# A change to a kernel

A Trainium2 kernel in raw Bass. Each change is traced through the code before it is run; then its result is given, and at the end why.

## The inputs

From the reference program:

~~~python
D_MODEL = 1024
BATCH = 1
SEQ = 256
DEPTH = 2
GRID_W = 64
CTX_LEN = 256
D_INNER = 2 * D_MODEL
SSD_WIDTH = D_INNER // 2
SSD_HEAD_DIM = 64
SSD_HEADS = SSD_WIDTH // SSD_HEAD_DIM
SSD_GROUPS = 2
SSD_STATE = 128
SSD_TAPS = 5
SSD_CHUNK = 128
CONF_WIDTH = D_INNER // 4
CONF_TAPS = 31
SC_WIDTH = D_INNER // 4
SC_TAPS = 3
D_FF = 2816
N_MOD = 9
MACARON_WEIGHT = 0.5
EPS = 1e-6
GN = SSD_GROUPS * SSD_STATE
XBC_WIDTH = SSD_WIDTH + 2 * GN
SSD_IN = XBC_WIDTH + 2 * SSD_HEADS
IN_WIDTH = SSD_IN + SSD_WIDTH + 2 * CONF_WIDTH + 3 * SC_WIDTH
kernel_name = "hybrid_ssd_conformer_shortconv_dit_block"
_drawn_inputs = setup_inputs
def setup_inputs(seed: int = 0) -> dict:
    key = jax.random.key(seed)
    ks = iter(jax.random.split(key, 32))
    nrm = lambda shape, s: jax.random.normal(next(ks), shape, jnp.float32) * s
    L = DEPTH
    dt0 = jnp.exp(jax.random.uniform(next(ks), (L, 2, SSD_HEADS), jnp.float32, np.log(1e-3), np.log(1e-1)))
    return {
        'x': nrm((BATCH, SEQ, D_MODEL), 1.0),
        'c': nrm((BATCH, D_MODEL), 1.0),
        'ctx': nrm((BATCH, CTX_LEN, D_MODEL), 1.0),
        'c_ctx': nrm((D_MODEL,), 1.0),
        'w_mod': nrm((L, D_MODEL, N_MOD * D_MODEL), D_MODEL ** -0.5),
        'b_mod': nrm((L, N_MOD * D_MODEL), 0.02),
        'norm_pre': 1.0 + nrm((L, 3, D_MODEL), 0.05),
        'norm_post': 1.0 + nrm((L, 3, D_MODEL), 0.05),
        'ffn_w_gate': nrm((L, 2, D_MODEL, D_FF), D_MODEL ** -0.5),
        'ffn_w_up': nrm((L, 2, D_MODEL, D_FF), D_MODEL ** -0.5),
        'ffn_w_down': nrm((L, 2, D_FF, D_MODEL), D_FF ** -0.5),
        'w_in': nrm((L, D_MODEL, IN_WIDTH), D_MODEL ** -0.5),
        'ssd_conv_w': nrm((L, SSD_TAPS, XBC_WIDTH), SSD_TAPS ** -0.5),
        'ssd_conv_b': nrm((L, XBC_WIDTH), 0.02),
        'ssd_dt_bias': dt0 + jnp.log(-jnp.expm1(-dt0)),
        'ssd_a_log': jnp.log(jax.random.uniform(next(ks), (L, 2, SSD_HEADS), jnp.float32, 1.0, 16.0)),
        'ssd_d': 1.0 + nrm((L, SSD_HEADS), 0.1),
        'ssd_norm': 1.0 + nrm((L, SSD_WIDTH), 0.05),
        'conf_conv_w': nrm((L, CONF_TAPS, CONF_WIDTH), CONF_TAPS ** -0.5),
        'conf_conv_b': nrm((L, CONF_WIDTH), 0.02),
        'conf_ln_g': 1.0 + nrm((L, CONF_WIDTH), 0.05),
        'conf_ln_b': nrm((L, CONF_WIDTH), 0.02),
        'sc_conv_w': nrm((L, SC_TAPS, SC_WIDTH), SC_TAPS ** -0.5),
        'sc_conv_b': nrm((L, SC_WIDTH), 0.02),
        'w_out': nrm((L, D_INNER, D_MODEL), D_INNER ** -0.5),
    }
def setup_inputs(seed=0):
    import zlib
    import numpy as np
    out = dict(_drawn_inputs(seed))
    spreads = {}
    factors = {'ssd_conv_b': 7.398,
     'ssd_d': 6.263,
     'ssd_norm': 3.129,
     'conf_conv_b': 8.0,
     'conf_ln_g': 5.852,
     'conf_ln_b': 35.163,
     'sc_conv_b': 7.854,
     'ctx': 4.19}
    for name, (base, spread) in spreads.items():
        noise = np.random.default_rng([zlib.crc32(name.encode()), seed]).standard_normal(out[name].shape)
        drawn = base * np.exp(spread * noise) if base else spread * noise
        out[name] = jnp.asarray(drawn.astype(out[name].dtype))
    for name, factor in factors.items():
        out[name] = (out[name] * factor).astype(out[name].dtype)
    return out
~~~

## The kernel

This version passes the check below. Parts that the changes do not touch are left out, as marked.

~~~python
from contextlib import ExitStack
import concourse.bass as bass
from concourse import mybir
F32 = mybir.dt.float32
F32R = mybir.dt.float32r
BF16 = mybir.dt.bfloat16
ALU = mybir.AluOpType
ACT = mybir.ActivationFunctionType
P = 128
CTX = 256
TOK = 512
TT = TOK // P
# ... lines 13 to 17 left out
class Signal:
    def __init__(self, sem):
        self.sem, self.base, self.count = sem, 0, 0
    def inc(self, n=1):
        self.count += n
        return self.sem
    def at(self, k):
        return k + self.base if not isinstance(k, int) or k > 0 else self.base
    def landed(self, k):
        return 16 * k + self.base
    def own(self, but=0):
        return self.count - but
class Kern:
    def end_phase(self, split_ahead=True):
        for s in self.signals:
            s.base = s.count
# ... lines 34 to 51 stand in the diff
    return w[k0 * P:(k0 + kn) * P, bass.ds(c0, 2 * P)].rearrange("(k p) n -> p k n", p=P)
def load_panel(K, sp, slot, src, kn):
    sp.dma_start(K.raw[:, slot, 0:kn, :], src).then_inc(K.raw_full[slot].inc(16), 16)
# ... lines 55 to 57 left out
    ins = K.nc.scalar.activation(K.wh[:, half, 0:kn, :], K.raw[:, slot, 0:kn, half * P:half * P + P],
                                 ACT.Copy)
# ... lines 60 to 62 left out
    ins = K.nc.vector.tensor_tensor(K.wl[:, half, 0:kn, :], K.raw[:, slot, 0:kn, half * P:half * P + P],
                                    r32(K.wh[:, half, 0:kn, :]), ALU.subtract)
# ... lines 65 to 68 left out
    for half in range(2):
        ins = K.nc.scalar.activation(K.wh[:, half, :, :], K.raw[:, 0, :, half * P:half * P + P], ACT.Copy)
        ins.then_inc(K.hi_done.inc(), 1)
def split_ahead_dve(K, dve):
    for half in range(2):
        dve.wait_ge(K.hi_done.sem, K.hi_done.own(1 - half))
        ins = K.nc.vector.tensor_tensor(K.wl[:, half, :, :], K.raw[:, 0, :, half * P:half * P + P],
                                        r32(K.wh[:, half, :, :]), ALU.subtract)
        ins.then_inc(K.lo_done.inc(), 1)
def product_half(K, pe, bank, half, kn, xh, xl, tok, first, last, nth, ready=None, after_k=None):
    t0, tn = tok
# ... lines 80 to 86 left out
        ins = K.nc.tensor.matmul(bank[:, 0:tn], K.wl[:, half, k, :], h, start=False, stop=last and k == kn - 1)
# ... lines 88 to 91 left out
    t0, tn = tok
# ... lines 93 to 95 left out
        for half, k in ((0, step), (1, step - behind)):
# ... lines 97 to 105 left out
def load_mod(K, sp, w_mod, q, panel):
    sp.wait_ge(K.mod_lo.sem, K.mod_lo.at(2 * panel))
    sp.dma_start(K.raw_mod[:, :, :], panel_src(w_mod, 0, 8, P * q)).then_inc(K.mod_full.inc(16), 16)
def mod_hi(K, act, h, parity, panel):
    act.wait_ge(K.mod_full.sem, K.mod_full.landed(panel + 1))
    act.wait_ge(K.mod_mm.sem, K.mod_mm.at(h))
    ins = K.nc.scalar.activation(K.mod_split[:, 0], K.raw_mod[:, :, parity * P:parity * P + P], ACT.Copy)
    ins.then_inc(K.mod_hi_done.inc(), 1)
def mod_lo(K, dve, h, parity):
    dve.wait_ge(K.mod_hi_done.sem, K.mod_hi_done.at(h + 1))
# ... lines 116 to 149 stand in the diff
    for t in range(tok[1] // P):
        ins = K.nc.tensor.matmul(K.bank[5][:, t:t + 1], src[:, t * P:t * P + P], K.ones[:, 0:1],
                                 start=j == 0 and t == 0, stop=j == n - 1, skip_group_check=True)
    ins.then_inc(K.stat_done.inc(), 1)
def rstd_dve(K, dve, tok, width, stats, nth):
    n = tok[1] // P
    dve.wait_ge(K.stat_done.sem, K.stat_done.at(stats))
    ins = K.nc.vector.tensor_scalar(K.ms[:, 0:n], K.bank[5][:, 0:n], 1.0 / width, EPS, ALU.mult, ALU.add)
    ins.then_inc(K.dve_step.inc(), 1)
    dve.wait_ge(K.dve_step.sem, K.dve_step.own())
    K.nc.vector.reciprocal(K.ms[:, 0:n], K.ms[:, 0:n]).then_inc(K.ms_ready.inc(), 1)
    dve.wait_ge(K.rstd_ready.sem, K.rstd_ready.at(nth))
    ins = K.nc.vector.tensor_tensor(
        K.diag[:, 0:n, :], K.ident[:, :].unsqueeze(1).to_broadcast([P, n, P]),
        K.rstd[:, 0:n].unsqueeze(2).to_broadcast([P, n, P]), ALU.mult)
# ... lines 165 to 172 left out
    ins = K.nc.tensor.matmul(K.bank[6][:, 0:n], K.ones[:, :],
                             K.diag[:, 0:n // P, :].rearrange("p t n -> p (t n)"), start=True, stop=True)
    ins.then_inc(K.rb_ready.inc(), 1)
def next_rms_act(K, act, tok, stats, nth):
    t0, tn = tok
# ... lines 178 to 180 left out
        ins = K.nc.scalar.activation(K.sq[:, j % 2, 0:tn], K.res[:, j, t0:t0 + tn], ACT.Square)
# ... lines 182 to 189 left out
def prenorm_act(K, act, layer, which, tok, un_buf, uh):
    t0, tn = tok
    for j in range(8):
        un = un_buf[:, j % 2, :]
        act.wait_ge(K.un_ready.sem, K.un_ready.at(j + 1))
        for s in range(2):
            if s * CTX >= t0:
                a = s * CTX - t0
                ins = K.nc.scalar.activation(un[:, a:a + CTX], un[:, a:a + CTX], ACT.Identity, scale=K.gain[:, j, s:s + 1],
                                             bias=K.mod[:, layer, 24 * which + j, s:s + 1])
# ... lines 200 to 202 left out
def prenorm_dve(K, dve, layer, which, tok, un_buf, uh, ul):
    t0, tn = tok
# ... lines 205 to 207 left out
        ins = nc.vector.tensor_tensor(un_buf[:, j % 2, 0:tn], K.res[:, j, t0:t0 + tn], K.bank[6][:, 0:tn], ALU.mult)
# ... lines 209 to 211 left out
    dve.wait_ge(K.dve_step.sem, K.dve_step.own())
    g = K.par[:, layer, 0, 72 + 8 * which:80 + 8 * which].unsqueeze(2).to_broadcast([P, 8, 2])
    nc.vector.tensor_tensor(K.gain[:, :, :], K.gain[:, :, :], g, ALU.mult).then_inc(K.dve_step.inc(), 1)
    dve.wait_ge(K.dve_step.sem, K.dve_step.own())
    normed(0)
    for j in range(8):
# ... lines 218 to 220 left out
        ins = nc.vector.tensor_tensor(ul[:, j, t0:t0 + tn], un_buf[:, j % 2, 0:tn], r32(uh[:, j, t0:t0 + tn]), ALU.subtract)
        ins.then_inc(K.ul_ready.inc(), 1)
# ... lines 223 to 228 stand in the diff
    nc.vector.tensor_tensor(K.pgain[:, :, :], K.pgain[:, :, :], g, ALU.mult).then_inc(K.pgain_ready.inc(), 1)
def post_tile_act(K, act, bank, j, tok, y, stats):
    t0, tn = tok
    if stats + j >= 2:
        act.wait_ge(K.stat_done.sem, K.stat_done.at(stats + j - 1))
# ... lines 234 to 240 left out
def residual_dve(K, dve, tok, y, stats, nth, norm_follows):
    t0, tn = tok
# ... lines 243 to 245 left out
    def add(tiles):
# ... lines 247 to 267 left out
    t0, tn = tok
    for j in range(POOL_TILES):
        pool.wait_ge(K.yr_ready.sem, K.yr_ready.at(j + 1))
        ins = K.nc.gpsimd.tensor_tensor(K.res[:, j, t0:t0 + tn], K.res[:, j, t0:t0 + tn], y[:, j, 0:tn], ALU.add)
        ins.then_inc(K.res_ready.inc(), 1)
def residual_rms_act(K, act, tok, y, nth):
    t0, tn = tok
# ... lines 275 to 279 left out
        ins = K.nc.scalar.activation(y[:, j, 0:tn], K.res[:, j, t0:t0 + tn], ACT.Square)
# ... lines 281 to 285 left out
def residual_rms_pe(K, pe, tok, y, nth):
    for i in range(4):
        pe.wait_ge(K.pair_ready.sem, K.pair_ready.at(i + 1))
        for t in range(tok[1] // P):
            ins = K.nc.tensor.matmul(K.bank[5][:, t:t + 1], y[:, 2 * i, t * P:t * P + P], K.ones[:, 0:1],
                                     start=i == 0 and t == 0, stop=i == 3, skip_group_check=True)
# ... lines 292 to 304 stand in the diff
        self.last = [p == max(q for q in range(len(order)) if order[q][0] == order[p][0]) for p in range(len(order))]
    def src(self, p):
        pair, part = self.order[p]
        return panel_src(self.w, self.kstart[part], self.parts[part], 2 * P * pair), self.parts[part]
    def sp(self, sp, following):
        K = self.K
# ... lines 311 to 321 left out
    def pe(self, pe, bank_free, before, ready):
        K, n = self.K, 0
        for p, (pair, part) in enumerate(self.order):
            k0 = self.kstart[part]
            for half in range(2):
# ... lines 327 to 332 left out
                product_half(K, pe, K.bank[2 * (pair % 2) + half], half, self.parts[part], lambda k: self.xh(k0 + k),
                             lambda k: self.xl(k0 + k), self.xtok, self.first[p], self.last[p], self.halves + n,
# ... lines 335 to 348 stand in the diff
        if self.norm_follows:
            residual_rms_pe(K, pe, self.tok, self.y, self.norms + 1)
    def act(self, act, skip=0):
        K = self.K
        for n in range(2 * self.n_panels + 2):
# ... lines 354 to 360 stand in the diff
            if n >= 2 and self.last[p - 1]:
                j = 2 * self.order[p - 1][0] + half
                act.wait_ge(K.half_done.sem, K.half_done.at(self.halves + n - 1))
# ... lines 364 to 368 left out
    def dve(self, dve, skip=0):
        K = self.K
        for n in range(2 * self.n_panels + 2):
            p, half, h = n // 2, n % 2, self.mod_h + n
            if skip <= n < 2 * self.n_panels:
# ... lines 374 to 392 stand in the diff
    w_gate, w_up, w_down = K.w_gate[layer, ff], K.w_up[layer, ff], K.w_down[layer, ff]
    w_mod = K.w_mod[mod_layer] if mod_layer is not None else None
    t0, tn = tok
    FT = K.d_ff // P
    pairs = FT // 2
    with ExitStack() as mem:
        tag = f"{layer}{which}"
# ... lines 400 to 415 stand in the diff
        def _(sp):
            def next_panels(i, gate, up):
                sp.wait_ge(K.lo_done.sem, K.lo_done.at(4 * i + 2))
                load_panel(K, sp, 0, *gate)
                if mods_loop:
                    load_mod(K, sp, w_mod, mod_q + 4 * i + 2, 2 * i + 1)
                sp.wait_ge(K.lo_done.sem, K.lo_done.at(4 * i + 4))
# ... lines 423 to 429 stand in the diff
            next_panels(pairs - 1, out.src(0), out.src(1))
            out.sp(sp, following)
        @block.tensor
        def _(pe):
            def trip(i, first):
                for half in range(4):
# ... lines 436 to 439 left out
                    elif not (first and half == 1):
# ... lines 441 to 451 stand in the diff
                pe.wait_ge(read.sem, read.at(FT))
            def hidden_there(n):
                if n in (0, 4):
                    pe.wait_ge(K.hl_done.sem, K.hl_done.at(16 if n == 0 else FT))
# ... lines 456 to 458 left out
            residual_pool(K, pool, tok, y)
# ... lines 460 to 468 stand in the diff
                act.wait_ge(K.prod_done.sem, K.prod_done.at(2 * i + j - 1))
                nc.scalar.activation(sil[:, j, 0:tn], K.bank[j][:, 0:tn], ACT.Silu).then_inc(K.silu_done.inc(), 1)
            def mod(i, n):
                if mods_loop:
                    mod_hi(K, act, 4 * i + n, n % 2, 2 * i + n // 2)
            def trip(i, first, last):
                if not first:
# ... lines 476 to 482 stand in the diff
                weight_hi(K, act, i, 1, 1, 8, 4 * i + 3)
                mod(i, 2)
                silu(i, 1)
                if not last:
                    weight_hi(K, act, i + 1, 0, 0, 8, 4 * i + 4)
# ... lines 488 to 500 stand in the diff
            prenorm_dve(K, dve, layer, which, tok, sil, uh, ul)
# ... lines 502 to 528 stand in the diff
                mod(i, 2, first)
                if not last:
                    weight_lo(K, dve, 0, 0, 8, 4 * i + 4)
                else:
# ... lines 533 to 547 stand in the diff
class ScanPlan:
    def __init__(self, last):
        self.seqs = (0, 1)
        self.with_y = {0: not last, 1: True}
        self.states = {0: [(0, 0), (1, 0), (1, 1), (0, 1)], 1: [(0, 0), (1, 1)]}
    @staticmethod
    def prev(seq, c, d):
        first = c == 0 if d == 0 else c == 1
# ... lines 556 to 572 left out
NH = len(HALVES)
# ... lines 574 to 590 left out
def mix_in(K, M, layer, last, following):
# ... lines 592 to 596 left out
    with ExitStack() as mem:
        def sb(name, shape, dt=F32):
            return mem.enter_context(nc.sbuf_tensor(f"{name}_{layer}", shape, dt))
# ... lines 600 to 605 left out
        with ExitStack() as early:
            def sb_early(name, shape, dt=F32):
                return early.enter_context(nc.sbuf_tensor(f"{name}_{layer}", shape, dt))
# ... lines 609 to 634 left out
        par = K.par[:, layer]
# ... lines 636 to 639 left out
        def _(sp):
            src = K.w_in[layer][:, DT0:DT0 + 32].rearrange("(k p) n -> p k n", p=P)
            sp.dma_start(wdt[:, :, :], src).then_inc(K.dtw_in.inc(16), 16)
            for p in range(NH // 2):
                panel = w_in_panel(K, layer, p + 2) if p + 2 < NH // 2 else following[p + 2 - NH // 2]
# ... lines 645 to 1150 left out
def mix_out(K, M, layer, last, following):
    nc = K.nc
    tok = LATENT if last else FULL
    t0, tn = tok
    with ExitStack() as mem:
        def sb(name, shape, dt=F32):
            return mem.enter_context(nc.sbuf_tensor(f"{name}_{layer}", shape, dt))
# ... lines 1158 to 1164 stand in the diff
        @block.sync
        def _(sp):
# ... lines 1167 to 1199 left out
        def _(dve):
            def normed(j):
                z = M.xbc[:, j, t0:t0 + tn]
                nc.vector.tensor_tensor(z, z, K.bank[6][:, 0:tn], ALU.mult).then_inc(K.yn_ready.inc(), 1)
            for i in range(8):
# ... lines 1205 to 1211 stand in the diff
            dve.wait_ge(K.rb_ready.sem, K.rb_ready.at(1))
            normed(0)
# ... lines 1214 to 1225 left out
def mixer(K, layer, last, following):
    nc = K.nc
    M = Kern()
    with ExitStack() as mem:
        def sb(name, shape, dt=F32):
            return mem.enter_context(nc.sbuf_tensor(f"{name}_{layer}", shape, dt))
# ... lines 1232 to 1237 left out
PACKS = 3
def param_rows(K, layer):
    I = K.inputs
    rows = lambda ap: ap.rearrange("(a p) -> a p", p=P)
# ... lines 1242 to 1255 left out
PACK_ROWS = (120, 124, 108)
def opening(K, following):
    nc, I = K.nc, K.inputs
    L = K.layers
    with ExitStack() as mem:
        xt = mem.enter_context(nc.sbuf_tensor("xt", [P, TT, 8 * P], F32))
        pr = mem.enter_context(nc.sbuf_tensor("pr", [P, L * PACKS, P], F32))
# ... lines 1263 to 1268 stand in the diff
            panel = K.raw[:, h // 2] if h < 4 else stage[:, h // 2 - 2]
            return panel[:, :, h % 2 * P:h % 2 * P + P]
        @block.sync
        def _(sp):
            sp.dma_start(cr[0:8, :], I["c_ctx"].rearrange("(a p) -> a p", p=P)).then_inc(K.cond_in.inc(16), 16)
            sp.dma_start(cr[8:16, :], I["c"][0].rearrange("(a p) -> a p", p=P)).then_inc(K.cond_in.inc(16), 16)
            for pack, row, src in param_rows(K, 0)[1::2]:
                sp.dma_start(pr[row:row + src.shape[0], pack, :], src).then_inc(K.params_in.inc(16), 16)
# ... lines 1277 to 1285 left out
            for layer in range(L):
                row = I["ssd_d"][layer].rearrange("(o h) -> o h", o=1).to_broadcast([P, 16])
                sp.dma_start(K.dload[:, layer, :], row).then_inc(K.small_in.inc(16), 16)
                for src, dst in ((I["ssd_dt_bias"], K.dtb), (I["ssd_a_log"], K.alog)):
                    row = src[layer].rearrange("(o d) h -> o (d h)", o=1).to_broadcast([P, 32])
# ... lines 1291 to 1295 left out
        def _(pool):
            def select(out, pattern, base, mult, op, fill, after):
                pool.wait_ge(K.const_step.sem, after)
                return nc.gpsimd.affine_select(out=out, in_=out, compare_op=op, fill=fill, base=base,
                                               pattern=pattern, channel_multiplier=mult)
            nc.gpsimd.memset(K.ones[:, :], 1.0).then_inc(K.const_step.inc(), 1)
            nc.gpsimd.memset(K.ident[:, :], 0.0).then_inc(K.const_step.inc(), 1)
            nc.gpsimd.memset(K.tri[:, 0, :], 1.0).then_inc(K.const_step.inc(), 1)
            nc.gpsimd.memset(K.tri[:, 1, :], 1.0).then_inc(K.const_step.inc(), 1)
            nc.gpsimd.memset(K.mask[:, 0, :], 0.0).then_inc(K.const_step.inc(), 1)
# ... lines 1306 to 1318 stand in the diff
        @block.tensor
        def _(pe):
            def params(layer):
                for n in range(PACKS):
                    rows = PACK_ROWS[n]
# ... lines 1324 to 1326 left out
                    if at >= 2:
                        pe.wait_ge(K.turned.sem, K.turned.at(at))
                    ins = nc.tensor.transpose(K.bank[1 + at % 2][:, 0:rows], pr[0:rows, at, :], K.ident[0:rows, 0:rows])
# ... lines 1330 to 1339 stand in the diff
            params(0)
            pe.wait_ge(K.cond_ready.sem, K.cond_ready.at(1))
            mods(0)
            pe.wait_ge(K.x_in.sem, K.x_in.at(16 * TT))
            for j in range(8):
                if j >= 4:
                    pe.wait_ge(K.res_ready.sem, K.res_ready.at(j - 3))
                elif j == 0:
                    pe.wait_ge(K.turned.sem, K.turned.at(1 + PACKS))
# ... lines 1349 to 1351 left out
            next_rms_pe(K, pe, FULL, 0, 1)
            pe.wait_ge(K.params_late.sem, K.params_late.at(16 * (L - 1) * len(param_rows(K, 0))))
# ... lines 1354 to 1360 stand in the diff
                for n in range(PACKS):
                    rows, at = PACK_ROWS[n], layer * PACKS + n
                    act.wait_ge(K.turn.sem, K.turn.at(2 + at + (8 if layer else 0)))
                    ins = nc.scalar.activation(K.par[:, layer, n, 0:rows], K.bank[1 + at % 2][:, 0:rows], ACT.Copy)
                    ins.then_inc(K.turned.inc(), 1)
            def mods(first):
                for h in range(first, first + 8):
                    full = K.raw_full[h // 2] if h < 4 else K.stage_full[h // 2 - 2]
                    act.wait_ge(full.sem, full.landed(1))
                    act.wait_ge(K.mod_mm.sem, K.mod_mm.at(h - 3))
                    ins = nc.scalar.activation(split[:, h % 4, 0], raw_mod(h), ACT.Copy)
                    ins.then_inc(K.mod_hi_done.inc(), 1)
            for pack, row, src in param_rows(K, 0)[0::2]:
                act.dma_start(pr[row:row + src.shape[0], pack, :], src).then_inc(K.params_in.inc(16), 16)
# ... lines 1375 to 1385 stand in the diff
            for j in range(8):
                act.wait_ge(K.turn.sem, K.turn.at(2 + PACKS + j))
                nc.scalar.activation(K.res[:, j, :], K.bank[j % 4][:, :], ACT.Copy).then_inc(K.res_ready.inc(), 1)
# ... lines 1389 to 1391 left out
            mods(8)
            split_ahead_act(K, act)
# ... lines 1394 to 1400 stand in the diff
            for h in range(16):
                if h == 8:
                    next_rms_dve(K, dve, FULL, 0, 1)
# ... lines 1404 to 1417 stand in the diff
                d = K.dload[h, :, :].rearrange("p l (j two) -> p l two j", two=2)[:, :, half, :]
                nc.vector.tensor_copy(K.dskip[h, :, :], d).then_inc(K.small_seen.inc(), 1)
    K.end_phase()
def closing(K):
    nc = K.nc
    with ExitStack() as mem:
        ot = mem.enter_context(nc.sbuf_tensor("ot", [P, 2, 8 * P], F32))
        block = mem.enter_context(nc.Block(no_gpsimd_drain=True))
        @block.tensor
        def _(pe):
            pe.wait_ge(K.res_ready.sem, K.res_ready.own())
# ... lines 1429 to 1448 left out
def hybrid_block(nc, inputs, out):
    K = Kern()
    K.nc, K.inputs, K.out = nc, inputs, out
    K.layers = inputs["w_mod"].shape[0]
    K.d_ff = inputs["ffn_w_gate"].shape[3]
    K.w_mod, K.w_gate, K.w_up, K.w_down = (inputs[n] for n in ("w_mod", "ffn_w_gate", "ffn_w_up", "ffn_w_down"))
    K.w_in, K.w_out = inputs["w_in"], inputs["w_out"]
    assert inputs["w_mod"].shape[1] == 8 * P and K.d_ff % (2 * P) == 0 and 16 * P < K.d_ff <= 24 * P
    L = K.layers
    with ExitStack() as ctx:
        def sb(name, shape, dt=F32):
            return ctx.enter_context(nc.sbuf_tensor(name, shape, dt))
        K.signals = []
        def signal(name):
            K.signals.append(Signal(ctx.enter_context(nc.semaphore(name))))
            return K.signals[-1]
        K.a_exp = signal("a_exp")
        K.act_read = signal("act_read")
        K.act_step = signal("act_step")
        K.b_ready = signal("b_ready")
        K.b_turned = signal("b_turned")
        K.cb_mm = signal("cb_mm")
        K.cb_ready = signal("cb_ready")
        K.cent_ready = signal("cent_ready")
        K.cond_in = signal("cond_in")
        K.cond_ready = signal("cond_ready")
        K.const_step = signal("const_step")
        K.conv_done = signal("conv_done")
        K.cum_read = signal("cum_read")
        K.cum_ready = signal("cum_ready")
        K.decay_ready = signal("decay_ready")
        K.diag_ready = signal("diag_ready")
        K.diff_ready = signal("diff_ready")
        K.dt_abs = signal("dt_abs")
        K.dt_exp = signal("dt_exp")
        K.dt_ln = signal("dt_ln")
        K.dt_out = signal("dt_out")
        K.dt_raw = signal("dt_raw")
        K.dt_ready = signal("dt_ready")
        K.dt_u = signal("dt_u")
        K.dtw_hi = signal("dtw_hi")
        K.dtw_in = signal("dtw_in")
        K.dtw_ready = signal("dtw_ready")
        K.dve_read = signal("dve_read")
        K.dve_step = signal("dve_step")
        K.e_ready = signal("e_ready")
        K.g_ready = signal("g_ready")
        K.half_done = signal("half_done")
        K.hh_done = signal("hh_done")
        K.hi_done = signal("hi_done")
        K.hl_done = signal("hl_done")
        K.ln_ready = signal("ln_ready")
        K.lo_done = signal("lo_done")
        K.m_ready = signal("m_ready")
        K.mean_ready = signal("mean_ready")
        K.mod_evac = signal("mod_evac")
        K.mod_fold = signal("mod_fold")
        K.mod_hi_done = signal("mod_hi_done")
        K.mod_lo = signal("mod_lo")
        K.mod_mm = signal("mod_mm")
        K.mod_row = signal("mod_row")
        K.mod_row_hi = signal("mod_row_hi")
        K.ms_ready = signal("ms_ready")
        K.off_mm = signal("off_mm")
        K.off_used = signal("off_used")
        K.pads_zero = signal("pads_zero")
        K.params_in = signal("params_in")
        K.params_late = signal("params_late")
        K.pgain_ready = signal("pgain_ready")
        K.prod_done = signal("prod_done")
        K.rb_ready = signal("rb_ready")
        K.res_ready = signal("res_ready")
        K.res_tail = signal("res_tail")
        K.yr_ready = signal("yr_ready")
        K.square_ready = signal("square_ready")
        K.pair_ready = signal("pair_ready")
        K.rstd_ready = signal("rstd_ready")
        K.silu_done = signal("silu_done")
        K.small_in = signal("small_in")
        K.small_seen = signal("small_seen")
        K.sq_ready = signal("sq_ready")
# ... lines 1530 to 1560 left out
        K.sq = sb("sq", [P, 2, TOK])
        K.diag = K.sq[:, 0, :].rearrange("p (t n) -> p t n", n=P)
# ... lines 1563 to 1571 stand in the diff
        K.identb = sb("identb", [P, P], BF16)
# ... lines 1573 to 1605 left out
~~~

## The check

Each version is built for the chip and then run in the instruction-level simulator with its race detector on. The run must end, and the outputs must be finite and agree with the reference within bounds. A version can fail by a data race, a semaphore race, a deadlock, NaN or inf, wrong values, a read of memory that it has not written, or a refusal by the build. The simulator fills memory that was never written with NaN and refuses most reads of bytes that still belong to an earlier tile.

## Change 1, to the kernel above

~~~diff
--- before.py
+++ after.py
@@ -34,18 +34,6 @@
         if split_ahead:
             for s in (self.hi_done, self.lo_done):
                 s.base -= 2
-    def loop(self, eng, first, end):
-        return CountedLoop(self, eng, first, end)
-class CountedLoop:
-    def __init__(self, K, eng, first, end):
-        self.K, self.trips, self.fori = K, end - first, eng.Fori(first, end)
-    def __enter__(self):
-        self.before = [s.count for s in self.K.signals]
-        return self.fori.__enter__()
-    def __exit__(self, *exc):
-        for s, b in zip(self.K.signals, self.before):
-            s.count += (s.count - b) * (self.trips - 1)
-        return self.fori.__exit__(*exc)
 def r32(ap):
     return ap.bitcast(F32)
 def panel_src(w, k0, kn, c0):
@@ -116,34 +104,42 @@
     ins = K.nc.vector.tensor_tensor(K.mod_split[:, 1], K.raw_mod[:, :, parity * P:parity * P + P],
                                     r32(K.mod_split[:, 0]), ALU.subtract)
     ins.then_inc(K.mod_lo.inc(), 1)
-def mod_mm(K, pe, h, parity, panel, split):
+COND_AT = P - 4
+def mod_mm(K, pe, h, split, group, group_h):
     pe.wait_ge(K.mod_lo.sem, K.mod_lo.at(h + 1))
-    pe.wait_ge(K.mod_row.sem, K.mod_row.at(panel))
+    if h == group_h and group:
+        pe.wait_ge(K.mod_row.sem, K.mod_row.at(group))
+    row, parity = 4 * ((h - group_h) // 2), h % 2
     for k in range(8):
-        cond = K.cond[:, 4 * k:4 * k + P]
+        cond = K.cond[:, COND_AT + P * k - row:COND_AT + P * k - row + P]
         out = K.bank[4][:, parity * 2 * P:(parity + 1) * 2 * P].rearrange("p (w n) -> p w n", w=2)
-        ins = K.nc.tensor.matmul(out, cond, split[:, :, k, :], start=k == 0, stop=k == 7)
+        ins = K.nc.tensor.matmul(out, cond, split[:, :, k, :], start=h == group_h and k == 0, stop=True, skip_group_check=True)
     ins.then_inc(K.mod_mm.inc(), 1)
-def mod_row(K, dve, panel):
-    dve.wait_ge(K.mod_mm.sem, K.mod_mm.at(2 * panel + 2))
-    dve.wait_ge(K.mod_fold.sem, K.mod_fold.at(panel))
-    parts = K.bank[4][0:4, :].rearrange("p (t w n) -> p w t n", w=2, n=P)
+def mod_rows_dve(K, dve, h, group):
+    dve.wait_ge(K.mod_mm.sem, K.mod_mm.at(h + 1))
+    dve.wait_ge(K.mod_fold.sem, K.mod_fold.at(group))
+    parts = K.bank[4][:, :].rearrange("p (t w n) -> p w t n", w=2, n=P)
     rows = K.rows[:, :].rearrange("p (t n) -> p t n", n=P)
     K.nc.vector.tensor_copy(rows, parts[:, 0]).then_inc(K.mod_row_hi.inc(), 1)
-    dve.wait_ge(K.mod_row_hi.sem, K.mod_row_hi.at(panel + 1))
+    dve.wait_ge(K.mod_row_hi.sem, K.mod_row_hi.at(group + 1))
     K.nc.vector.tensor_tensor(rows, rows, parts[:, 1], ALU.add).then_inc(K.mod_row.inc(), 1)
-def mod_fold(K, pe, panel):
-    pe.wait_ge(K.mod_row.sem, K.mod_row.at(panel + 1))
-    pe.wait_ge(K.mod_evac.sem, K.mod_evac.at(panel))
+def mod_turn_pe(K, pe, group):
+    pe.wait_ge(K.mod_row.sem, K.mod_row.at(group + 1))
+    pe.wait_ge(K.mod_evac.sem, K.mod_evac.at(2 * group))
     for t in range(2):
-        ins = K.nc.tensor.matmul(K.bank[7][:, 2 * t:2 * t + 2], K.rows[:, t * P:t * P + P], K.fold[:, :],
-                                 start=True, stop=True)
+        ins = K.nc.tensor.transpose(K.bank[7][:, t * P:t * P + P], K.rows[:, t * P:t * P + P], K.ident[:, :])
     ins.then_inc(K.mod_fold.inc(), 1)
-def mod_out(K, dve, layer, q, panel):
-    dve.wait_ge(K.mod_fold.sem, K.mod_fold.at(panel + 1))
-    bias = K.par[:, layer, 0, bass.ds(q, 2)].unsqueeze(2).to_broadcast([P, 2, 2])
-    ins = K.nc.vector.tensor_tensor(K.mod[:, layer, bass.ds(q, 2), :],
-                                    K.bank[7][:, 0:4].rearrange("p (q s) -> p q s", s=2), bias, ALU.add)
+def mod_out_dve(K, dve, layer, q, panels, group):
+    dve.wait_ge(K.mod_fold.sem, K.mod_fold.at(group + 1))
+    turned = K.bank[7][:, 0:2 * P].rearrange("p (t j i) -> p t j i", t=2, i=4)[:, :, 0:panels, :]
+    out = K.mod[:, layer, q:q + 2 * panels, :].rearrange("p (j t) s -> p t j s", t=2)
+    bias = K.par[:, layer, 0, q:q + 2 * panels].rearrange("p (j t) -> p t j", t=2)
+    for t in range(2):
+        ins = K.nc.vector.tensor_tensor(out[:, t], turned[:, t, :, 0:2], bias[:, t].unsqueeze(2).to_broadcast([P, panels, 2]), ALU.add)
+    ins.then_inc(K.mod_evac.inc(), 1)
+    dve.wait_ge(K.mod_evac.sem, K.mod_evac.at(2 * group + 1))
+    for t in range(2):
+        ins = K.nc.vector.tensor_tensor(out[:, t], out[:, t], turned[:, t, :, 2:4], ALU.add)
     ins.then_inc(K.mod_evac.inc(), 1)
 def stats_pe(K, pe, src, tok, j, n, nth):
     pe.wait_ge(K.sq_ready.sem, K.sq_ready.at(nth + 1))
@@ -223,6 +219,7 @@
 def post_gain_dve(K, dve, layer, which, weight):
     nc = K.nc
     gate = K.mod[:, layer, 8 * (3 * which + 2):8 * (3 * which + 3), :]
+    dve.wait_ge(K.mod_evac.sem, K.mod_evac.own())
     nc.vector.tensor_scalar(K.pgain[:, :, :], gate, weight, None, ALU.mult).then_inc(K.dve_step.inc(), 1)
     dve.wait_ge(K.dve_step.sem, K.dve_step.own())
     g = K.par[:, layer, 0, 96 + 8 * which:104 + 8 * which].unsqueeze(2).to_broadcast([P, 8, 2])
@@ -292,13 +289,14 @@
         ins.then_inc(K.stat_done.inc(), 1)
     rstd_pe(K, pe, tok, nth)
 class OutProduct:
-    def __init__(self, K, w, parts, order, xh, xl, tok, xtok, y, halves, panels, stats, norms, norm_follows, mods=0,
+    def __init__(self, K, w, parts, order, xh, xl, tok, xtok, y, halves, panels, stats, norms, norm_follows, gain, mods=0,
                  mod_h=0, mod_layer=0, mod_q=0):
         self.K, self.w, self.parts, self.xh, self.xl, self.tok, self.xtok, self.y = K, w, parts, xh, xl, tok, xtok, y
         self.order = order
         self.halves, self.panels, self.stats, self.norms = halves, panels, stats, norms
         self.mods, self.mod_h, self.mod_layer, self.mod_q = mods, mod_h, mod_layer, mod_q
-        self.norm_follows = norm_follows
+        self.norm_follows, self.gain = norm_follows, gain
+        self.mod_group = 1 if mod_h else 0
         self.kstart = [sum(parts[:n]) for n in range(len(parts))]
         self.n_panels = len(order)
         self.first = [p == min(q for q in range(len(order)) if order[q][0] == order[p][0]) for p in range(len(order))]
@@ -335,14 +333,14 @@
                              ready.get(n))
                 h = self.mod_h + n
                 if n < self.mods:
-                    mod_mm(K, pe, h, half, h // 2, K.mod_split)
-                if half == 1 and 2 <= h and n <= self.mods:
-                    mod_fold(K, pe, h // 2 - 1)
+                    mod_mm(K, pe, h, K.mod_split, self.mod_group, self.mod_h)
+                if n == 0 and self.mod_group:
+                    mod_turn_pe(K, pe, 0)
                 if self.last[p] and pair >= 1:
                     stats_pe(K, pe, K.sq[:, half, :], self.tok, j - 2, 8, self.stats + j - 2)
+                if self.mods and n == min(self.mods + 1, 2 * self.n_panels - 1):
+                    mod_turn_pe(K, pe, self.mod_group)
                 n += 1
-        if self.mods:
-            mod_fold(K, pe, (self.mod_h + self.mods) // 2 - 1)
         for j in (6, 7):
             stats_pe(K, pe, K.sq[:, j % 2, :], self.tok, j, 8, self.stats + j)
         rstd_pe(K, pe, self.tok, self.norms)
@@ -354,7 +352,7 @@
             p, half, h = n // 2, n % 2, self.mod_h + n
             if skip <= n < 2 * self.n_panels:
                 weight_hi(K, act, self.panels + p // 2, p % 2, half, self.parts[self.order[p][1]], self.halves + n)
-            if n == 0:
+            if n == 2:
                 act.wait_ge(K.pgain_ready.sem, K.pgain_ready.at(1))
             if 1 <= n <= self.mods:
                 mod_hi(K, act, h - 1, 1 - half, (h - 1) // 2)
@@ -374,19 +372,19 @@
                 weight_lo(K, dve, p % 2, half, self.parts[self.order[p][1]], self.halves + n)
             if 1 <= n <= self.mods:
                 mod_lo(K, dve, h - 1, 1 - half)
-            if half == 1 and h - 1 >= 2 and n <= self.mods + 1 and self.mods:
-                mod_row(K, dve, (h - 1) // 2 - 1)
-            if 1 <= n <= self.mods:
-                if half == 1 and (h - 1) // 2 >= 2:
-                    self.mod_out(dve, (h - 1) // 2 - 2)
+            if n == 0 and self.mod_group:
+                mod_rows_dve(K, dve, self.mod_h - 1, 0)
+            if n == 1:
+                if self.mod_group:
+                    mod_out_dve(K, dve, self.mod_layer, self.mod_q - self.mod_h, self.mod_h // 2, 0)
+                self.gain(dve)
+            if self.mods and n == self.mods + 1:
+                mod_rows_dve(K, dve, self.mod_h + self.mods - 1, self.mod_group)
         if self.mods:
-            for back in (2, 1):
-                self.mod_out(dve, (self.mod_h + self.mods) // 2 - back)
+            mod_out_dve(K, dve, self.mod_layer, self.mod_q, self.mods // 2, self.mod_group)
         residual_dve(K, dve, self.tok, self.y, self.stats + 8, self.norms, self.norm_follows)
         if self.norm_follows:
             residual_rms_dve(K, dve, self.tok, self.stats + 8, self.norms + 1)
-    def mod_out(self, dve, panel):
-        mod_out(self.K, dve, self.mod_layer, self.mod_q + 2 * panel - self.mod_h, panel)
 def feed_forward(K, layer, which, tok, mod_layer, mod_q, mods_loop, mods_down, following):
     nc = K.nc
     ff = which // 2
@@ -400,16 +398,19 @@
         if mods_loop or mods_down:
             K.raw_mod = mem.enter_context(nc.sbuf_tensor("raw_mod" + tag, [P, 8, 2 * P], F32))
             K.mod_split = mem.enter_context(nc.sbuf_tensor("mod_split" + tag, [P, 2, 8, P], F32R))
+            K.rows = mem.enter_context(nc.sbuf_tensor("mod_rows" + tag, [P, 2 * P], F32))
         hh = mem.enter_context(nc.sbuf_tensor("hh" + tag, [P, FT, tn], F32R))
+        with ExitStack() as under:
+            hf = under.enter_context(nc.sbuf_tensor("hf" + tag, [P, FT, tn], F32))
         hl = mem.enter_context(nc.sbuf_tensor("hl" + tag, [P, FT, tn], F32R))
         with ExitStack() as up_mem:
             uh = up_mem.enter_context(nc.sbuf_tensor("uh" + tag, [P, 8, TOK], F32R))
             ul = up_mem.enter_context(nc.sbuf_tensor("ul" + tag, [P, 8, TOK], F32R))
             sil = up_mem.enter_context(nc.sbuf_tensor("sil" + tag, [P, 2, TOK], F32))
-            hf = up_mem.enter_context(nc.sbuf_tensor("hf" + tag, [P, 2, TOK], F32))
         y = mem.enter_context(nc.sbuf_tensor("y" + tag, [P, 8, TOK], F32))
         out = OutProduct(K, w_down, (8, 8, FT - 16), [(pair, part) for pair in range(4) for part in range(3)], lambda k: hh[:, k, :], lambda k: hl[:, k, :], tok, (0, tn), y,
-                         4 * pairs, pairs, 0, 1, bool(following), mods_down, 4 * pairs if mods_loop else 0, mod_layer,
+                         4 * pairs, pairs, 0, 1, bool(following),
+                         lambda dve: post_gain_dve(K, dve, layer, which, 0.5), mods_down, 4 * pairs if mods_loop else 0, mod_layer,
                          mod_q + (4 * pairs if mods_loop else 0))
         block = mem.enter_context(nc.Block(no_gpsimd_drain=True))
         @block.sync
@@ -423,7 +424,7 @@
                 load_panel(K, sp, 1, *up)
             if mods_loop:
                 load_mod(K, sp, w_mod, mod_q, 0)
-            with K.loop(sp, 0, pairs - 1) as i:
+            for i in range(pairs - 1):
                 next_panels(i, (panel_src(w_gate, 0, 8, 2 * P * i + 2 * P), 8), (panel_src(w_up, 0, 8, 2 * P * i + 2 * P), 8))
                 if mods_loop:
                     load_mod(K, sp, w_mod, mod_q + 4 * i + 4, 2 * i + 2)
@@ -441,11 +442,9 @@
                         product_half(K, pe, K.bank[half], half % 2, 8, lambda k: uh[:, k, :], lambda k: ul[:, k, :], tok,
                                      True, True, 4 * i + half)
                     if mods_loop:
-                        mod_mm(K, pe, 4 * i + half, half % 2, 2 * i + half // 2, K.mod_split)
-                        if half % 2 and not (first and half == 1):
-                            mod_fold(K, pe, 2 * i - 1 + half // 2)
+                        mod_mm(K, pe, 4 * i + half, K.mod_split, 0, 0)
             trip(0, True)
-            with K.loop(pe, 1, pairs) as i:
+            for i in range(1, pairs):
                 trip(i, False)
             def bank_free(pair):
                 read = (K.silu_done, K.prod_done)[pair]
@@ -460,9 +459,9 @@
         @block.scalar
         def _(act):
             prenorm_act(K, act, layer, which, tok, sil, uh)
-            def hidden_hi(f, at):
+            def hidden_hi(f):
                 act.wait_ge(K.prod_done.sem, K.prod_done.at(f + 1))
-                ins = nc.scalar.activation(hh[:, bass.ds(f, 1), :].rearrange("p a n -> p (a n)"), hf[:, at, 0:tn], ACT.Copy)
+                ins = nc.scalar.activation(hh[:, f, :], hf[:, f, :], ACT.Copy)
                 ins.then_inc(K.hh_done.inc(), 1)
             def silu(i, j):
                 act.wait_ge(K.half_done.sem, K.half_done.at(4 * i + j + 1))
@@ -476,7 +475,7 @@
                     weight_hi(K, act, i, 0, 1, 8, 4 * i + 1)
                 mod(i, 0)
                 if not first:
-                    hidden_hi(2 * i - 1, 1)
+                    hidden_hi(2 * i - 1)
                 weight_hi(K, act, i, 1, 0, 8, 4 * i + 2)
                 mod(i, 1)
                 silu(i, 0)
@@ -488,13 +487,13 @@
                 else:
                     weight_hi(K, act, pairs, 0, 0, out.parts[0], 4 * pairs)
                 mod(i, 3)
-                hidden_hi(2 * i, 0)
+                hidden_hi(2 * i)
             trip(0, True, False)
-            with K.loop(act, 1, pairs - 1) as i:
+            for i in range(1, pairs - 1):
                 trip(i, False, False)
             trip(pairs - 1, False, True)
             weight_hi(K, act, pairs, 0, 1, out.parts[0], 4 * pairs + 1)
-            hidden_hi(FT - 1, 1)
+            hidden_hi(FT - 1)
             out.act(act, skip=2)
         @block.vector
         def _(dve):
@@ -502,27 +501,21 @@
             def product(i, j):
                 dve.wait_ge(K.silu_done.sem, K.silu_done.at(2 * i + j + 1))
                 dve.wait_ge(K.half_done.sem, K.half_done.at(4 * i + 2 + j + 1))
-                ins = nc.vector.tensor_tensor(hf[:, j, 0:tn], sil[:, j, 0:tn], K.bank[2 + j][:, 0:tn], ALU.mult)
+                ins = nc.vector.tensor_tensor(hf[:, 2 * i + j, :], sil[:, j, 0:tn], K.bank[2 + j][:, 0:tn], ALU.mult)
                 ins.then_inc(K.prod_done.inc(), 1)
-            def hidden_lo(f, at):
+            def hidden_lo(f):
                 dve.wait_ge(K.hh_done.sem, K.hh_done.at(f + 1))
-                h = bass.ds(f, 1)
-                ins = nc.vector.tensor_tensor(hl[:, h, :].rearrange("p a n -> p (a n)"), hf[:, at, 0:tn],
-                                              r32(hh[:, h, :]).rearrange("p a n -> p (a n)"), ALU.subtract)
+                ins = nc.vector.tensor_tensor(hl[:, f, :], hf[:, f, :], r32(hh[:, f, :]), ALU.subtract)
                 ins.then_inc(K.hl_done.inc(), 1)
             def mod(i, n, first):
                 if mods_loop:
                     mod_lo(K, dve, 4 * i + n, n % 2)
-                    if n == 2 or n == 0 and not first:
-                        mod_row(K, dve, 2 * i - 1 + n // 2)
-                    if n % 2 == 0 and not first:
-                        mod_out(K, dve, mod_layer, mod_q + 2 * (2 * i - 2 + n // 2), 2 * i - 2 + n // 2)
             def trip(i, first, last):
                 if not first:
                     weight_lo(K, dve, 0, 1, 8, 4 * i + 1)
                 mod(i, 0, first)
                 if not first:
-                    hidden_lo(2 * i - 1, 1)
+                    hidden_lo(2 * i - 1)
                 weight_lo(K, dve, 1, 0, 8, 4 * i + 2)
                 mod(i, 1, first)
                 weight_lo(K, dve, 1, 1, 8, 4 * i + 3)
@@ -533,15 +526,14 @@
                     weight_lo(K, dve, 0, 0, out.parts[0], 4 * pairs)
                 mod(i, 3, first)
                 product(i, 0)
-                hidden_lo(2 * i, 0)
+                hidden_lo(2 * i)
                 product(i, 1)
             trip(0, True, False)
-            with K.loop(dve, 1, pairs - 1) as i:
+            for i in range(1, pairs - 1):
                 trip(i, False, False)
             trip(pairs - 1, False, True)
             weight_lo(K, dve, 0, 1, out.parts[0], 4 * pairs + 1)
-            hidden_lo(FT - 1, 1)
-            post_gain_dve(K, dve, layer, which, 0.5)
+            hidden_lo(FT - 1)
             out.dve(dve, skip=2)
     K.end_phase(bool(following))
 CHUNKS = 2
@@ -1158,7 +1150,8 @@
         xh, xl = sb("out_xh", [P, 16, TOK], F32R), sb("out_xl", [P, 16, TOK], F32R)
         y = sb("mix_y", [P, 8, TOK])
         out = OutProduct(K, K.w_out[layer], (8, 8), MIX_ORDER, lambda k: xh[:, k, :], lambda k: xl[:, k, :],
-                         tok, tok, y, 0, 0, 8, 2, True)
+                         tok, tok, y, 0, 0, 8, 2, True,
+                         lambda dve: post_gain_dve(K, dve, layer, 1, 1.0))
         block = mem.enter_context(nc.Block(no_gpsimd_drain=True))
         gain = K.par[:, layer, 2, 100:108]
         conv = lambda i: (M.yc if i < GRP_T else M.ys)[:, i % GRP_T, t0:t0 + tn]
@@ -1205,7 +1198,6 @@
                 dve.wait_ge(K.xh_ready.sem, K.xh_ready.at(i + 1))
                 ins = nc.vector.tensor_tensor(xl[:, 8 + i, t0:t0 + tn], conv(i), r32(xh[:, 8 + i, t0:t0 + tn]), ALU.subtract)
                 ins.then_inc(K.xl_ready.inc(), 1)
-            post_gain_dve(K, dve, layer, 1, 1.0)
             weight_lo(K, dve, 1, 0, 8, 2)
             rstd_dve(K, dve, tok, 8 * P, 8, 1)
             weight_lo(K, dve, 1, 1, 8, 3)
@@ -1263,6 +1255,7 @@
         cr = mem.enter_context(nc.sbuf_tensor("cr", [16, P], F32))
         stage = mem.enter_context(nc.sbuf_tensor("stage", [P, 6, 8, 2 * P], F32))
         split = mem.enter_context(nc.sbuf_tensor("mod_split", [P, 4, 2, 8, P], F32R))
+        K.rows = mem.enter_context(nc.sbuf_tensor("mod_rows", [P, 2 * P], F32))
         block = mem.enter_context(nc.Block(no_gpsimd_drain=True))
         x_tiles = [I["ctx"][0, t * P:(t + 1) * P, :] for t in range(2)] + [I["x"][0, t * P:(t + 1) * P, :] for t in range(2)]
         def raw_mod(h):
@@ -1306,13 +1299,10 @@
             nc.gpsimd.memset(K.mask[:, 1, :], 0.0).then_inc(K.const_step.inc(), 1)
             nc.gpsimd.memset(K.identb[:, :], 0.0).then_inc(K.const_step.inc(), 1)
             nc.gpsimd.memset(K.cond[:, :].bitcast(F32), 0.0).then_inc(K.const_step.inc(), 1)
-            nc.gpsimd.memset(K.fold[:, :], 0.0).then_inc(K.const_step.inc(), 1)
             n = K.const_step.count
             line = [[-1, P]]
             select(K.ident[:, :], line, 0, 1, ALU.not_equal, 1.0, n).then_inc(K.const_step.inc(), 1)
             select(K.identb[:, :], line, 0, 1, ALU.not_equal, 1.0, n).then_inc(K.const_step.inc(), 1)
-            select(K.fold[:, :], [[-1, 2]], 0, 1, ALU.not_equal, 1.0, n).then_inc(K.const_step.inc(), 1)
-            select(K.fold[:, :], [[-1, 2]], -2, 1, ALU.not_equal, 1.0, n + 3).then_inc(K.const_step.inc(), 1)
             for d, (step, mult) in enumerate((([[1, P]], -1), (line, 1))):
                 select(K.tri[:, d, :], step, 0, mult, ALU.is_ge, 0.0, n).then_inc(K.const_step.inc(), 1)
                 select(K.mask[:, d, :], step, 0, mult, ALU.is_ge, NEG, n).then_inc(K.const_step.inc(), 1)
@@ -1330,10 +1320,8 @@
                     ins.then_inc(K.turn.inc(), 1)
             def mods(first):
                 for h in range(first, first + 8):
-                    mod_mm(K, pe, h, h % 2, h // 2, split[:, h % 4])
-                    if h % 2 and h > 1:
-                        mod_fold(K, pe, h // 2 - 1)
-            pe.wait_ge(K.const_step.sem, K.const_step.at(17))
+                    mod_mm(K, pe, h, split[:, h % 4], 0, 0)
+            pe.wait_ge(K.const_step.sem, K.const_step.at(14))
             pe.wait_ge(K.cond_in.sem, K.cond_in.at(32))
             nc.tensor.transpose(K.bank[0][:, 0:16], cr[:, :], K.ident[0:16, 0:16]).then_inc(K.turn.inc(), 1)
             pe.wait_ge(K.params_in.sem, K.params_in.at(16 * len(param_rows(K, 0))))
@@ -1354,7 +1342,7 @@
             for layer in range(1, L):
                 params(layer)
             mods(8)
-            mod_fold(K, pe, 7)
+            mod_turn_pe(K, pe, 0)
         @block.scalar
         def _(act):
             def params(layer):
@@ -1375,11 +1363,11 @@
             for t in range(TT):
                 act.dma_start(xt[:, t, :], x_tiles[t]).then_inc(K.x_in.inc(16), 16)
             act.wait_ge(K.turn.sem, K.turn.at(1))
-            act.wait_ge(K.const_step.sem, K.const_step.at(17))
+            act.wait_ge(K.const_step.sem, K.const_step.at(14))
             ins = nc.scalar.activation(K.condf[:, :, :], K.bank[0][:, 0:16].rearrange("p (s k) -> p k s", k=8), ACT.Silu)
             ins.then_inc(K.act_step.inc(), 1)
             act.wait_ge(K.act_step.sem, K.act_step.own())
-            cond = K.cond[:, 0:32].rearrange("p (k c) -> p k c", c=4)
+            cond = K.cond[:, COND_AT:COND_AT + 8 * P].rearrange("p (k c) -> p k c", c=P)
             nc.scalar.activation(cond[:, :, 0:2], K.condf[:, :, :], ACT.Copy).then_inc(K.turned.inc(), 1)
             params(0)
             mods(0)
@@ -1394,7 +1382,7 @@
         @block.vector
         def _(dve):
             dve.wait_ge(K.turned.sem, K.turned.at(1))
-            cond = K.cond[:, 0:32].rearrange("p (k c) -> p k c", c=4)
+            cond = K.cond[:, COND_AT:COND_AT + 8 * P].rearrange("p (k c) -> p k c", c=P)
             ins = nc.vector.tensor_tensor(cond[:, :, 2:4], K.condf[:, :, :], r32(cond[:, :, 0:2]), ALU.subtract)
             ins.then_inc(K.cond_ready.inc(), 1)
             dve.wait_ge(K.turned.sem, K.turned.at(1 + PACKS))
@@ -1404,14 +1392,9 @@
                 dve.wait_ge(K.mod_hi_done.sem, K.mod_hi_done.at(h + 1))
                 ins = nc.vector.tensor_tensor(split[:, h % 4, 1], raw_mod(h), r32(split[:, h % 4, 0]), ALU.subtract)
                 ins.then_inc(K.mod_lo.inc(), 1)
-                if h % 2 == 0 and h >= 2:
-                    mod_row(K, dve, h // 2 - 1)
-                if h % 2 == 0 and h >= 4:
-                    mod_out(K, dve, 0, h - 4, h // 2 - 2)
-            mod_row(K, dve, 7)
+            mod_rows_dve(K, dve, 15, 0)
             split_ahead_dve(K, dve)
-            for panel in (6, 7):
-                mod_out(K, dve, 0, 2 * panel, panel)
+            mod_out_dve(K, dve, 0, 0, 8, 0)
             dve.wait_ge(K.small_in.sem, K.small_in.at(16 * 3 * L))
             for half in range(2):
                 h = slice(64 * half, 64 * half + 64)
@@ -1563,9 +1546,7 @@
         K.par = sb("par", [P, L, PACKS, P])
         K.mod = sb("mod", [P, L, 72, 2])
         K.condf = sb("condf", [P, 8, 2])
-        K.cond = sb("cond", [P, 28 + P], F32R)
-        K.rows = sb("rows", [4, 2 * P])
-        K.fold = sb("fold", [4, 2])
+        K.cond = sb("cond", [P, COND_AT + 8 * P], F32R)
         K.gain, K.pgain = sb("gain", [P, 8, 2]), sb("pgain", [P, 8, 2])
         K.ms, K.rstd = sb("ms", [P, TT]), sb("rstd", [P, TT])
         K.ident, K.ones = sb("ident", [P, P]), sb("ones", [P, P])
~~~

### Trace

1. Hunks in order.
 - `CountedLoop` and `loop` are removed.
 - `mod_mm` now slides a 128-column window over a wider `K.cond` and sums a whole group in bank 4. `mod_rows_dve`, `mod_turn_pe` and `mod_out_dve` replace the per-panel row, fold and out. Signals: mod_mm, mod_row_hi, mod_row, mod_fold, mod_evac. Banks 4 and 7.
 - `post_gain_dve` gains a wait on mod_evac and moves into `OutProduct.dve` at n == 1. The ACT pgain wait moves from n == 0 to n == 2.
 - feed_forward: `K.rows` is local, `hf` becomes [P, FT, tn] in the bytes of `hl`, and the loops are unrolled.
 - mix_out passes the gain callback.
 - opening: its own `K.rows`, no fold, const_step 17 to 14, new cond layout.
 - Globals: cond grows; rows and fold go.

2. Window of cond. `COND_AT` = 124, and blocks sit at 124+128k, four columns each. The slice starts at 124+128k-row. For row 0, k=7 it ends at 252+896 = 1148, the size of cond. For row 84 (panel 21), k=1 it covers 168..295 with its block at 252..255, which is output row 84. Can a neighbour block enter? The next block starts at 252+128k, at or past the exclusive end; the previous ends at 128k, not past the start while row <= 124. 44 halves give row 84, so no neighbour enters.

3. Who writes cond? GPSIMD memsets the whole tensor, ACT writes `cond[:, :, 0:2]` after const_step 14, DVE writes 2:4 after `turned.at(1)`, and PE waits `cond_ready`. Count of const_step: memsets ones, ident, tri x2, mask x2, identb, cond = 8; selects ident, identb, tri x2, mask x2 = 6. That is 14, as both waits say.

4. Accumulation in bank 4. `start=h == group_h and k == 0` fires once per group. Does h=1 (columns 256..511), with no start, add to stale data? The Trainium skill's PSUM page says the first matmul clears the bits of the whole 2 KiB bank on the quadrants written; M is 128, so all four. The first write to columns 256..511 therefore overwrites. Later panels add zero to other rows and their product to rows 4j..4j+3. All 128 rows and 512 columns are finite before the read. In the printed code, other tenants use banks 0-3, 5, 6 and 7, so no other start clears bank 4. Closed.

5. Readout. `parts` is p w t n over columns t*256+w*128+n, matching `out` at parity*256. The copy reads w=0, waits mod_row_hi, then adds w=1: one PSUM input each. Transposing gives bank 7 [n, t*128+4j+i], and `turned` splits t=2, j=32, i=4. `out` is q+2j+t. i=0:2 holds hi and 2:4 lo, as the old fold summed them. The first adds take the bias; the wait `mod_evac.at(2 * group + 1)` follows the t=1 add, and VectorE is strict FIFO, so t=0 is also finished. Operands are 3-D, f32 and start at partition 0.

6. Group 0 to group 1, FT=22, pairs=11, mod_h=44.
 - DVE n=0: `mod_rows_dve(43, 0)` waits mod_mm 44, which the last trip's half 3 gives; mod_row reaches 1.
 - PE n=0: product, then `mod_mm(44)` waits mod_lo 45 and mod_row 1, then `mod_turn_pe(0)`.
 - ACT n=1: `mod_hi(44)` waits mod_mm 44. DVE n=1: `mod_lo(44)` comes before `mod_out_dve`, which waits mod_fold 1.

 Is there a cycle? mod_lo 45 needs only mod_hi and DVE n=0, neither of which needs PE n=0. None. The start at h=44 follows mod_row 1, whose add is the last bank 4 reader, so no bank conflict.

7. End of group 1. With mods=12, DVE n=13 waits mod_mm 56 and mod_fold 1; PE turns at n=13 after its product, which needs DVE's n=13 weight_lo, issued earlier in that trip. With mods=24, PE turns at n=23 while DVE gathers at n=25. DVE n=24 needs ACT's mod_hi at n=24, which needs earlier PE work. ACT's visible post-tile waits at 24 need stats through 4, and those precede the turn at n=23. No cycle. Bank 7 reuse waits mod_evac 2, two per group. With mods=0 after a loop, n=0 and n=1 still close group 0. With no loop, group is 0 and the base waits hold.

8. Is the gate written before post_gain? For layer 0 the opening covers q 0..15 as `mod_out_dve(K, dve, 0, 0, 8, 0)`. If the first feed-forward continues at 16, its gate 16..23 lies in group 0, written immediately before `self.gain(dve)`. The call that sets mod_q is left out. `mod_evac.own()` counts DVE's own increments emitted so far, so the read follows them. ACT reads pgain only in post tiles, at n >= 2; the wait at n == 2 precedes them. In mix_out DVE reaches n=1 without needing ACT's n=2. Closed.

9. hf under hl. `under` closes before `hl` is allocated, with equal shape and width, so the stack gives both the same bytes. Does some write destroy a live value? product writes hf[f]; ACT `hidden_hi(f)` waits prod_done f+1, reads it and raises hh_done; `hidden_lo(f)` waits hh_done f+1 and writes hl[f] over hf[f] element by element, at the same addresses. tensor_tensor has no mode that splits one stream in halves, and the overlap is exact. PE waits hl_done 16 or 22. f=0 and f=21 follow the same chain. The slots are distinct, so the old two-slot reuse needs no wait. `sil` keeps its own wait, `prod_done.at(2 * i + j - 1)`.

10. Unrolling. sp i=0..9 and last 10, pe 1..10, act and dve 1..9 and 10: the same trip counts. `Signal.at` accepts integers, and counts now grow per emitted increment, so phase bases agree.

11. Opening. PE mods run h=0..15 in one group; rows wait for mod_mm 16; split_ahead precedes mod_out, which waits for the turn. `split[:, h % 4]` reuse still waits mod_mm h-3. `K.rows` is written in full by the copy before the transpose.

12. Space. cond grows from 624 to 4592 bytes; rows and fold leave the globals (1032 bytes). Feed-forward adds rows 1024 but loses hf 4096: net smaller. The mixer carries about 2.9 KiB more; its total is in left-out lines. Any other `K.loop` caller would also be unseen.

13. The riskiest access is hl written over hf, closed by `dve.wait_ge(K.hh_done.sem, K.hh_done.at(f + 1))`; next is the restart of bank 4, closed by the mod_row wait. No fault was found. The remaining doubt is mixer space. The forecast is a pass.

Verdict before the run: it passes the check (chance of passing: 87 in 100).

### Result

The version passed the check. It also gave the right result on a Trainium2 chip.

## Why change 1 passed

A near version failed with a data race:

~~~text
RaceCondition: Single-core race (core 0)
READ(mod) without proper synchronization with prior op WRITE(mod) which is DVE instruction #186, but this READ is only synchronized with DVE instructions through #185.
Prior Instruction I-3905 : DVE TensorTensor wait:S[mod_evac]>=3 out=[dt.float32@mod_set+32:[[288, 128], [4, 22], [1, 2]]] in=[dt.float32@mod_set+32:[[288, 128], [4, 22], [1, 2]], dt.float32@bank7_set+2:[[512, 128], [4, 22], [1, 2]]] op=AluOpType.add 
[cut]
~~~

From that version to this one:

~~~diff
--- before.py
+++ after.py
@@ -220,4 +220,5 @@
     nc = K.nc
     gate = K.mod[:, layer, 8 * (3 * which + 2):8 * (3 * which + 3), :]
+    dve.wait_ge(K.mod_evac.sem, K.mod_evac.own())
     nc.vector.tensor_scalar(K.pgain[:, :, :], gate, weight, None, ALU.mult).then_inc(K.dve_step.inc(), 1)
     dve.wait_ge(K.dve_step.sem, K.dve_step.own())
~~~

The weakest place is the new adjacency on VectorE. At `n == 1`, `mod_out_dve` is followed directly by `self.gain(dve)`, and `post_gain_dve` reads `gate` from `K.mod`. Inside `mod_out_dve`, the wait `K.mod_evac.at(2 * group + 1)` covers only the first pair of adds. The second pair, which adds `turned[:, t, :, 2:4]`, is followed by no wait there.

The kept line is `dve.wait_ge(K.mod_evac.sem, K.mod_evac.own())`, the only line in which the near version differs. Its message names write I-3905: out `mod_set+32` with `[4, 22]`, and input `bank7_set+2`. That is the second-pair add for t=0, starting at q 16 and covering 22 panels. It is instruction #186, while the read is ordered only through #185. The reader is cut off; it is likely the `tensor_scalar` on `gate`, q 16..23.

The deciding rule comes from a skill page: on VectorE, program order does not make a read-after-write safe, and a semaphore does. In the kernel before the change, gate panels were written trips earlier. PE `mod_fold` waited on `mod_evac` and DVE `mod_row` waited on `mod_fold`, which ordered them. The near version on a chip: not run.

The trace in hindsight. Step 8 decided it: it quoted the `mod_evac.own()` wait and had the read follow the adds. It did not say that the last two adds have no other wait, and step 13 ranked hl over hf above this access. Step 8 left mod_q open; the near message's `mod_set+32` and 22 panels confirm q 16 and group 0. Steps 7 (other mods counts) and 12 (mixer space, other `K.loop` callers) leaned on left-out lines; the pass settles that this build fits and ends.

To carry over. When a VectorE reader is moved directly behind VectorE writes of the same tile, check that it waits on the semaphore of the last write, since an earlier wait inside the writer may cover only its first instructions.
